# A change to a kernel

A Trainium2 kernel in raw Bass. Each change is traced through the code before it is run; then its result is given, and at the end why.

## The inputs

From the reference program:

~~~python
D_MODEL = 1024
BATCH = 1
SEQ = 512
DEPTH = 1
GRID_W = 64
HEAD_DIM = 64
A_HEADS = D_MODEL // (2 * HEAD_DIM)
A_KV_HEADS = A_HEADS // 4
A_WINDOW = 128
A_BLOCK = 128
B_HEADS = D_MODEL // (2 * HEAD_DIM)
B_KH_MAX = 8
B_KW = 16
D_FF = 4 * D_MODEL
EPS = 1e-6
A_WIDTH = A_HEADS * HEAD_DIM
A_KV_WIDTH = A_KV_HEADS * HEAD_DIM
B_WIDTH = B_HEADS * HEAD_DIM
IN_WIDTH = A_WIDTH + 2 * A_KV_WIDTH + 3 * B_WIDTH + 2 * D_MODEL
DEPTH_2 = 2
N_HEADS = D_MODEL // 128
QK_NOPE_DIM = 64
QK_ROPE_DIM = 32
QK_HEAD_DIM = QK_NOPE_DIM + QK_ROPE_DIM
V_HEAD_DIM = 64
ATTN_WIDTH = N_HEADS * V_HEAD_DIM
Q_LORA_RANK = D_MODEL // 4
KV_LORA_RANK = D_MODEL // 4
ROPE_THETA = 10000.0
Q_BLOCK = 128
FOURIER_WIDTH = D_MODEL // 2
FOURIER_GROUP_DIM = 128
N_FOURIER_GROUPS = FOURIER_WIDTH // FOURIER_GROUP_DIM
N_BRANCHES = 2
NORM_EPS = 1e-6
IN_WIDTH_2 = (Q_LORA_RANK + KV_LORA_RANK + QK_ROPE_DIM + ATTN_WIDTH
            + 2 * FOURIER_WIDTH + N_BRANCHES * D_MODEL)
def setup_inputs(seed=0):
    out = dict(first_inputs(seed))
    for name, value in second_inputs(seed + 1).items():
        if name != "x":
            out[name + "_2"] = value
    return out
def setup_inputs(seed=0):
    import zlib
    import numpy as np
    out = dict(_drawn_inputs(seed))
    spreads = {}
    factors = {'norm_mix': 8.0,
     'b_gate': 8.0,
     'sink': 8.0,
     'rpb': 6.852,
     'norm_mlp': 3.139,
     'norm_final': 2.822,
     'norm_g_2': 4.31,
     'q_latent_g_2': 8.0,
     'kv_latent_g_2': 8.0,
     'w_uq_2': 3.374,
     'q_head_g_2': 8.0,
     'k_head_g_2': 8.0,
     'b_merge_2': 8.0}
    for name, (base, spread) in spreads.items():
        noise = np.random.default_rng([zlib.crc32(name.encode()), seed]).standard_normal(out[name].shape)
        drawn = base * np.exp(spread * noise) if base else spread * noise
        out[name] = __import__('jax').numpy.asarray(drawn.astype(out[name].dtype))
    for name, factor in factors.items():
        out[name] = (out[name] * factor).astype(out[name].dtype)
    return out
~~~

## The kernel

This version passes the check below. Parts that the changes do not touch are left out, as marked.

~~~python
from contextlib import ExitStack
import numpy as np
import concourse.bass as bass
from concourse import mybir
F32 = mybir.dt.float32
F32R = mybir.dt.float32r
ALU = mybir.AluOpType
ACT = mybir.ActivationFunctionType
AX_X = mybir.AxisListType.X
P = 128
SEQ = 512
D = 1024
KT = D // P
TT = SEQ // P
HEADS = 8
HD = 64
# ... lines 17 to 24 left out
GRID_W = 64
KH, KW = 8, 16
# ... lines 27 to 34 left out
TAB_PAD = 64
TAB_H = (2 * KH - 1) * GRID_W
TAB = 8192
BLOCK = KW
HANG = KW // 2
WINDOW = 2 * BLOCK
B_KEYS = (slice(0, 2), slice(1, 3), slice(2, 4), slice(3, None, -3))
B_CHUNKS = ((0, 2), (1, 3), (1, 3), (2, 4))
B_BIAS = (0, 1, 1, 2)
BIAS_ROWS = HEADS * (2 * KH - 1)
RPB_COLUMNS = ((KW - 1 - HANG, 2 * KW - 1 - HANG), (0, 2 * KW - 1))
SLIDING = (((0, HANG - 1),), ((0, BLOCK),), ((HANG, BLOCK),))
RESTING = (((HANG - 1, BLOCK),), (), ((0, HANG),))
TABLE_DMAS = 6 + 2 + 6
J_IN, J_MERGE, J_OUT, J_MLP = 0, 9, 21, 25
QA_PIECES = 2 * HALF
QA_MORE = QA_PIECES - 2
# ... lines 52 to 59 stand in the diff
S_A, S_B, S_N2, S_NF, S_L, SL = 2, 34, 66, 68, 69, 36
U_A, U_B, U_L, UL = 0, 32, 64, 32
AHEAD = 3
LP_MERGE, LP_LAT, LP_HEAD = 0, 2 * KT, 2 * KT + 4
LP_N = LP_HEAD + 2 * QK
PASSES = ((0, 0), (0, 1), (1, 0))
FOURIER = (("dim", 0), ("dim", 1), ("seq", 0), ("dim", 2), ("seq", 1), ("turn", 0), ("dim", 3), ("seq", 2), ("turn", 1),
           ("seq", 3))
BRANCH_AT = {5: 2, 9: 3}
GATE_AT = 3
LOW_AT = {2: (1, 0), 4: (1, 1), 6: (1, 2), 7: (1, 3), 8: (2, 0), 10: (2, 1), 11: (2, 2), 12: (2, 3),
          15: (3, 0), 16: (3, 1), 18: (3, 2), 19: (3, 3)}
HEAD_SQUARES = ((0, 1), (2, 3), (4, 5), (6, 7), (), (), (), ())
# ... lines 73 to 97 left out
    def value(self):
        v = self.k
        for r, per in self.terms:
            v = r * per + v
        return v
# ... lines 103 to 106 left out
        K = Core()
        K.a, K.out = a, out
# ... lines 109 to 125 left out
def allocate(nc, ctx, K):
    def sb(name, shape, dt):
        return ctx.enter_context(nc.sbuf_tensor(name, shape, dt))
    def semaphore(name):
        return ctx.enter_context(nc.semaphore(name))
    K.lp_all = sb("lp_all", [P, LAYERS, LP_N], F32)
    K.r4 = sb("r4", [P, TT], F32)
    K.v4 = sb("v4", [P, TT], F32)
    K.d4 = sb("d4", [P, TT], F32)
    K.lat_v = sb("lat_v", [P, 2 * TT], F32)
    K.lat_d = sb("lat_d", [P, 2 * TT], F32)
    K.lat_r = sb("lat_r", [P, 2 * TT], F32)
    K.nm = sb("nm", [P, 4], F32)
    raw0 = (nc.sbuf_base + 31) // 32 * 32
    assert raw0 % 2048 == 0
    K.raw = sb("raw", [P, 2, SLAB], F32)
    K.w = sb("w", [P, 2, 2, SLAB], F32R)
    K.x = sb("x", [P, KT, SEQ], F32)
    K.gx = sb("gx", [P, 2, KT, SEQ], F32R)
    K.rstd = sb("rstd", [P, SEQ], F32)
    K.sumsq = sb("sumsq", [P, SEQ], F32)
    K.sq = sb("sq", [P, 2, SEQ], F32)
    K.t = sb("t", [P, 3, SEQ], F32)
# ... lines 149 to 153 left out
    K.ident = sb("ident", [P, P], F32)
    K.ones = sb("ones", [P, P], F32)
    K.rope = sb("rope", [P, TT, ROPE], F32)
    K.head_gain = sb("head_gain", [P, 2, 4], F32)
    K.lp = sb("lp", [P, LP_N], F32)
    K.hs = sb("hs", [P, 2, TT * HEADS], F32)
    K.hd_ = sb("hd_", [P, 2, TT * HEADS], F32)
    K.hr = sb("hr", [P, 2, TT * HEADS], F32)
    K.gains = sb("gains", [P, 4, KT], F32)
    K.norm_all = sb("norm_all", [P, LAYERS + 1, KT], F32)
    K.norm_next = sb("norm_next", [P, KT], F32)
    K.bg = sb("bg", [P, 2 * KT], F32)
    K.sink = sb("sink", [P, HEADS], F32)
    K.den = sb("den", [P, 4], F32)
    K.rden = sb("rden", [P, 4], F32)
    K.prior = sb("prior", [P, TT], F32)
    K.prior2 = sb("prior2", [P, TT], F32)
    K.zeros = sb("zeros", [P, 1], F32)
    K.spare = sb("spare", [P, 1], F32)
    K.unused = sb("unused", [P, 1], F32)
    def at(name, kb, shape, dt, start=None):
        off = (a0 if start is None else start) + kb * 1024
        return nc.alloc_sbuf_tensor_at(name, shape, dt, offset=int(off))
    pt0 = at("pt0", 0, [P, 2, TT, 2, P], F32R, p0)
    K.pt = {"L": [pt0, K.w[:, 0, 1, :].rearrange("p (q k e c) -> p q k e c", q=2, k=TT, e=2)]}
    K.pt["A"] = K.pt["B"] = [pt0, at("pt1", 0, [P, 2, TT, 2, P], F32R, raw0 + SLAB * 4)]
    K.hsq = at("hsq", 0, [P, 2, HEADS * QK], F32, p0)
    K.sraw = at("sraw", 0, [P, SCOL + SEQ], F32, p0)
    K.outside = at("outside", 6, [P, TAB // P], F32, p0)
    K.rt = at("rt", 6, [P, 2, 2 * P], F32, p0)
    K.qa = at("qa", 0, [P, 2, HALF, SEQ], F32R)
    K.qsa = at("qsa", 0, [P, 2, HALF, SEQ], F32R)
    K.ka = at("ka", 16, [P, 2, SEQ], F32R)
    K.ka1 = at("ka1", 0, [P, 2, SEQ], F32R, raw0)
    K.va = at("va", 20, [P, 2, TT, P], F32R)
    K.qb = at("qb", 24, [P, 2, HALF, SEQ], F32R)
    K.qsb = at("qsb", 24, [P, 2, HALF, SEQ], F32R)
    K.kvb = at("kvb", 40, [P, 2 * 2 * HALF * SEQ], F32R)
    K.kb1 = K.w[:, 0, :, :].rearrange("p h (t s) -> p h t s", t=HALF)
    n = 2 * HALF * SEQ
    K.kb = K.kvb[:, 0:n].rearrange("p (h t s) -> p h t s", h=2, t=HALF)
    K.vb = K.kvb[:, n:2 * n].rearrange("p (h t s) -> p h t s", h=2, t=TT)
# ... lines 196 to 201 stand in the diff
    K.xin = at("xin", 24, [P, TT, D], F32)
    K.xout = at("xout", 0, [P, TT, D], F32)
    K.v = at("v", 0, [P, 2, TT, SEQ], F32R)
    K.vp = at("vp", 0, [P, TT, HEADS, 2, HD], F32R)
    K.qk = at("qk", 16, [P, 2, TT, HEADS * QK], F32)
    K.ab = at("ab", 40, [P, 2, 2, TT, SCOL], F32R)
    K.qkh = K.ab[:, :, :, :, :].rearrange("p r h t s -> p (r h t s)").rearrange(
        "p (r q h s) -> p r q h s", r=2, q=2, h=2)
    K.u = at("u", 56, [P, 2, 4, SEQ], F32R)
    K.kpe = at("kpe", 78, [P, SEQ], F32)
    K.z = at("z", 72, [P, 4, SEQ], F32)
    K.sw = at("sw", 80, [P, 2, SCOL], F32R)
    K.alt = at("alt", 82, [P, SEQ], F32R)
    K.sig2 = at("sig2", 16, [P, 4, SEQ], F32)
    K.m2 = at("m2", 24, [P, 2, KT, SEQ], F32R)
    K.halves = at("halves", 0, [P, 2, SEQ], F32, raw0 + SLAB * 4)
    K.z_low = at("z_low", 4, [P, 2, SEQ], F32, raw0 + SLAB * 4)
    K.ab_last = at("ab_last", 0, [P, 2, TT, SCOL], F32R, p0)
    K.odd = at("odd", 0, [P, 2, SEQ // 2], F32, raw0)
    K.unfolded = at("unfolded", 2, [P, 2, SEQ], F32, raw0)
    K.last_halves = at("last_halves", 24, [P, 2, SEQ], F32)
    K.last_z_low = at("last_z_low", 28, [P, SEQ], F32)
    K.G = [ctx.enter_context(nc.psum_tensor(f"G{i}", [P, 512], F32)) for i in range(GB)]
    K.S = [ctx.enter_context(nc.psum_tensor(f"S{i}", [P, 512], F32)) for i in range(2)]
    K.T = [ctx.enter_context(nc.psum_tensor(f"T{i}", [P, 512], F32)) for i in range(2)]
    K.tabs = [nc.dram_tensor(f"bias_table{i}", (TAB,), F32).ap() for i in range(2)]
    K.rows = nc.dram_tensor("bias_rows", (3 * BLOCK * BIAS_ROWS * WINDOW,), F32).ap()
    K.x_in = [semaphore(f"x_in{i}") for i in range(4)]
    K.qa_in = [semaphore(f"qa_in{i}") for i in range(4)]
    K.qa_used = semaphore("qa_used")
    K.gain_full = semaphore("gain_full")
    K.gain0_ok = semaphore("gain0_ok")
    K.ident_in = semaphore("ident_in")
    K.gain_in = semaphore("gain_in")
    K.par_in = semaphore("par_in")
    K.ones_ok = semaphore("ones_ok")
    K.zero_ok = semaphore("zero_ok")
    K.tab_filled = semaphore("tab_filled")
    K.tab_in = semaphore("tab_in")
    K.w_hi = semaphore("w_hi")
    K.w_lo = semaphore("w_lo")
    K.group_in = semaphore("group_in")
    K.group_hi = semaphore("group_hi")
    K.group_lo = semaphore("group_lo")
    K.fold_ok = semaphore("fold_ok")
    K.va_full = semaphore("va_full")
    K.ka1_in = semaphore("ka1_in")
    K.ka_in = semaphore("ka_in")
    K.kb1_in = semaphore("kb1_in")
    K.kb_in = semaphore("kb_in")
    K.pt_zero = semaphore("pt_zero")
    K.tile_full = semaphore("tile_full")
    K.tile_out = semaphore("tile_out")
    K.split_hi = semaphore("split_hi")
    K.split_lo = semaphore("split_lo")
    K.s_full = semaphore("s_full")
    K.s_taken = semaphore("s_taken")
    K.sq_ok = semaphore("sq_ok")
    K.sum_ok = semaphore("sum_ok")
    K.gx_hi = semaphore("gx_hi")
    K.gx_lo = semaphore("gx_lo")
    K.stat_sqrt = semaphore("stat_sqrt")
    K.prior_ok = semaphore("prior_ok")
    K.prior_diag = semaphore("prior_diag")
    K.prior_full = semaphore("prior_full")
    K.prior_taken = semaphore("prior_taken")
    K.gain_ok = semaphore("gain_ok")
    K.next_ok = semaphore("next_ok")
    K.stat_rec = semaphore("stat_rec")
    K.stat_diag = semaphore("stat_diag")
    K.x_gain = semaphore("x_gain")
    K.x_fin = semaphore("x_fin")
    K.exp_ok = semaphore("exp_ok")
    K.rden_ok = semaphore("rden_ok")
    K.sink_ok = semaphore("sink_ok")
    K.probs_ok = semaphore("probs_ok")
    K.trans_full = semaphore("trans_full")
    K.pt_hi = semaphore("pt_hi")
    K.pt_lo = semaphore("pt_lo")
    K.pv_done = semaphore("pv_done")
    K.qk_hi = semaphore("qk_hi")
    K.sig_ok = semaphore("sig_ok")
    K.mix_ok = semaphore("mix_ok")
    K.up_sq = semaphore("up_sq")
    K.lp_ok = semaphore("lp_ok")
    K.lat_sq = semaphore("lat_sq")
    K.lat_sum = semaphore("lat_sum")
    K.lat_sqrt = semaphore("lat_sqrt")
    K.lat_rec = semaphore("lat_rec")
    K.k_out = semaphore("k_out")
    K.kpe_ok = semaphore("kpe_ok")
    K.kpe_full = semaphore("kpe_full")
    K.head_sq = semaphore("head_sq")
    K.head_red = semaphore("head_red")
    K.head_v = semaphore("head_v")
    K.head_sqrt = semaphore("head_sqrt")
    K.head_rec = semaphore("head_rec")
    K.head_scaled = semaphore("head_scaled")
    K.key_ok = semaphore("key_ok")
    K.rope_ok = semaphore("rope_ok")
    K.qk_ready = semaphore("qk_ready")
# ... lines 303 to 308 stand in the diff
    K.fz_ok = semaphore("fz_ok")
    K.low_ok = semaphore("low_ok")
    K.ab_hi = semaphore("ab_hi")
    K.w_in_sem = [semaphore(f"slab_in{i}") for i in range(2)]
    K.biasa_in = [semaphore(f"biasa_in{i}") for i in range(2)]
    K.biasb_in = [semaphore(f"biasb_in{i}") for i in range(2)]
    K.rows_in = semaphore("rows_in")
def in_tiles():
    tiles = [(1, t, "q", ("qa", t)) for t in range(HALF)]
    tiles += [(2, 1, "turn", ("va", 0)), (2, 0, "k", ("ka", 0))]
    tiles += [(3 + t // 2, t % 2, "q", ("qb", t)) for t in range(HALF)]
    tiles += [(5 + t // 2, t % 2, "turn", ("vb", t)) for t in range(HALF)]
    tiles += [(7 + t // 2, t % 2, "k", ("kb", t)) for t in range(HALF)]
# ... lines 322 to 337 left out
def in_halves(K, to, src):
    name, t = to
    q = {"qa": K.qsa, "qb": K.qsb}[name]
    for e in range(2):
        r, other = slice(e * HD, (e + 1) * HD), slice((1 - e) * HD, (2 - e) * HD)
        hi, lo = q[r, e, t, :], q[other, e, t, :]
        if name == "qb":
            hi, lo = blocks(hi)[:, ::-1, :, ::-1], blocks(lo)[:, ::-1, :, ::-1]
        yield hi, lo, in_shape(to, src[r, :])
def in_shape(to, ap):
    if to[0] in ("va", "vb"):
        return ap.rearrange("p (t c) -> p t c", t=TT)
    return grid(ap) if to[0] == "qb" else ap
# ... lines 351 to 356 left out
def in_places(to, t, g):
# ... lines 358 to 360 left out
    if to[0] == "vb":
        rows = g.rearrange("p (r c) -> p r c", r=KH)
        inner = rows[:, :, HANG:-HANG].rearrange("p r (b c) -> p r b c", c=BLOCK)
# ... lines 364 to 366 left out
class Heads:
    def __init__(self, K, kind, layer=0):
        self.kind, self.layer = kind, layer
        self.u0 = {"AB": Num(U_A), "L": Num(U_L, (layer, UL))}[kind]
        self.s0 = {"AB": Num(S_A), "L": Num(S_L + 4, (layer, SL))}[kind]
        self.g0 = {"AB": Num(G_A), "L": Num(G_L + 40, (layer, GL))}[kind]
        self.total = len(kind) * HEADS * TT
        self.scaled = Num(1, (layer, 1))
        self.qk0 = Num(0, (layer, 2 * HEADS))
        self.f0 = Num(F_L + 40, (layer, FL)) if kind == "L" else None
        self.K = K
    def where(self, n):
        h, i = n // TT % HEADS, n % TT
        lo, hi = {"A": (max(0, i - 1), min(TT, i + 2)), "B": B_CHUNKS[i], "L": (0, TT)}[self.at(n)]
        return h // 2, h % 2, i, lo, hi
    def at(self, n):
        return self.kind[n // (HEADS * TT)]
    def g_out(self, h):
        return self.g0 + (h if self.kind != "L" else (6 + 3 * h if h < HEADS - 2 else 2 * HEADS + h))
    def out_bank(self, h):
        return self.K.G[h % 2 if self.kind != "L" else self.g_out(h) % GB]
    def gates_at(self, n):
        return {"A": GATES_A, "B": GATES_B}[self.at(n)].get(n % (2 * TT), 0) if self.kind != "L" else 0
# ... lines 390 to 397 left out
    def last_of(self, n):
        return (n - 6) // TT if n >= 6 and n % TT == 2 else None
    def turned(self, n):
        h = n // TT + 2
        return h if self.kind == "L" and n % TT == TT - 1 and h < HEADS else None
    def rows(self, h, ap):
        return grid(ap) if self.at(h * TT) == "B" else ap.rearrange("p (i c) -> p i c", c=P)
    def in_order(self, h, ap):
        return blocks(ap)[:, ::-1, :, ::-1] if self.at(h * TT) == "B" else self.rows(h, ap)
# ... lines 407 to 416 left out
def program_sync(nc, sp, K):
    a = K.a
    def slab(j, pieces, pairs=None):
        sp.wait_ge(K.w_lo, (j - 1 + QA_MORE if (j - 3).k >= 0 else Num(HALF)).value())
        if pairs is not None:
# ... lines 422 to 442 left out
    def pair(wa, wb, c0, permuted):
        def cols(w):
            return w[:, c0] if not isinstance(c0, int) else w[:, c0:c0 + SCOL]
        def pieces(raw):
# ... lines 447 to 450 left out
            rows = cols(wa).rearrange("(e k p) n -> e p k n", e=2, p=HD)
            return [(dst[e * HD:(e + 1) * HD, 0:HALF, :], rows[e], 16) for e in range(2)] + [second]
        return pieces
    xs = a["x"][0].rearrange("(t p) d -> p t d", p=P)
    for i in range(4):
        c = slice(i * D // 4, (i + 1) * D // 4)
# ... lines 457 to 487 left out
    for i, (c0, c1) in enumerate(RPB_COLUMNS):
        rows = K.tabs[i][TAB_PAD:TAB_PAD + HEADS * TAB_H].rearrange("(r c) -> r c", c=GRID_W)
        sp.dma_start(rows[:, c0:c1], a["rpb"][0].rearrange("h r c -> (h r) c")[:, c0:c1]).then_inc(K.tab_in, 16)
    sp.wait_ge(K.tab_in, 32)
    def bias_table(v, o, c0, c1, y0, y1, tab, first, step):
        src = bass.AP(K.tabs[tab].tensor, TAB_PAD + first, [[step, c1 - c0], [GRID_W, BIAS_ROWS], [1, y1 - y0]])
        dst = bass.AP(K.rows.tensor, ((v * BLOCK + c0) * 2 + o) * BIAS_ROWS * BLOCK + y0,
# ... lines 495 to 504 left out
    def bias_rows(h):
        for v in range(3):
            src = bass.AP(K.rows.tensor, (v * 2 * BLOCK * BIAS_ROWS + h * (2 * KH - 1)) * BLOCK,
# ... lines 508 to 513 left out
    def doubled(keys, keys1, keys_in, keys1_in):
        for r in range(2):
            sp.dma_start(keys1[r * HD:(r + 1) * HD].bitcast(F32), keys[0:HD].bitcast(F32)).then_inc(keys1_in, 16)
        sp.wait_ge(keys1_in, 32)
        sp.dma_start(keys[0:HD].bitcast(F32), keys[HD:P].bitcast(F32)).then_inc(keys_in, 16)
    def kb_doubled(t):
        if t:
            sp.wait_ge(K.kb1_in, 32 * t)
            sp.dma_start(K.kb[0:HD, :, t - 1, :].bitcast(F32), K.kb[HD:P, :, t - 1, :].bitcast(F32)).then_inc(K.kb_in, 16)
        if t < HALF:
            for r in range(2):
                sp.dma_start(K.kb1[r * HD:(r + 1) * HD, :, t, :].bitcast(F32),
                             K.kb[0:HD, :, t, :].bitcast(F32)).then_inc(K.kb1_in, 16)
# ... lines 527 to 575 left out
    for l in range(LAYERS):
# ... lines 577 to 593 left out
        def z_halves(h):
            t, e, A = h // 2, h % 2, Heads(K, "L", l)
            r = slice(e * HD, (e + 1) * HD)
            sp.wait_ge(K.tile_out, (A.g_out(h) + 1).value())
# ... lines 598 to 600 left out
            for to, half in ((K.z[r, t, :], halves[0:HD, e, :]), (z_low[r, :], halves[HD:P, e, :])):
# ... lines 602 to 613 left out
    g_end = G_L + LAYERS * GL
# ... lines 615 to 618 left out
def program_pool(nc, pool, K):
# ... lines 620 to 627 left out
    def probabilities(A):
        for n in range(A.total):
            _, _, _, lo, hi = A.where(n)
            c = slice(A.first(n), A.first(n) + (hi - lo) * P)
            pool.wait_ge(K.rden_ok, (A.u0 + n + 1).value())
            p = K.t[:, n % 3, c]
            nc.gpsimd.tensor_tensor(p, p, K.rden[:, n % 4:n % 4 + 1].broadcast_to([P, (hi - lo) * P]),
                                    ALU.mult).then_inc(K.probs_ok, 1)
            if A.kind == "L" and n % TT == 1 and n // TT + 2 < HEADS:
                key_scaled(A.layer, n // TT + 2)
            if A.kind == "L" and n == GATE_AT:
                fourier_gated(A.layer, TT - 1)
            if A.kind == "L" and n in LOW_AT:
# ... lines 641 to 646 stand in the diff
                b = n - HEADS * TT
                if b == 1:
# ... lines 649 to 654 stand in the diff
    def clear_b(i):
        pool.wait_ge(K.pv_done, HEADS * TT // 2 - 1 + i)
        nc.gpsimd.memset(K.pt["B"][i][:, :, 3 * i, 1 - i, :].bitcast(F32), 0.0).then_inc(K.pt_zero, 1)
    def scaled_x(k):
        pool.wait_ge(K.prior_taken, 1)
        pool.wait_ge(K.x_gain, k + 1)
        nc.gpsimd.tensor_tensor(K.x[:, k, :], K.x[:, k, :], K.sumsq[:, :], ALU.mult).then_inc(K.x_fin, 1)
    def mixed(sig, h0, g0):
        for m in range(2):
            pool.wait_ge(K.tile_out, (g0 + 4 + 2 * m + 2).value())
            pool.wait_ge(K.split_lo, (h0 + m - 1).value())
            nc.gpsimd.tensor_tensor(K.t[:, m, :], sig[:, m, :], sig[:, 2 + m, :], ALU.add).then_inc(K.mix_ok, 1)
# ... lines 667 to 674 left out
    def rotate(l, q, i):
        half = ROPE // 2
        ts = slice(2 * i, 2 * i + 2)
# ... lines 678 to 691 left out
        nc.gpsimd.tensor_tensor(x1, x1, rb, ALU.subtract).then_inc(K.rope_ok, 1)
# ... lines 693 to 704 left out
    def fourier_gated(l, grp):
        if grp == 0:
            pool.wait_ge(K.pool_ok, Num(4, (l, 12)).value())
        pool.wait_ge(K.tile_out, Num(G_L + fourier_tile(grp, "seq"), (l, GL)).value())
        nc.gpsimd.tensor_tensor(K.z[:, grp, :], K.unfolded[:, grp % 2, :], K.z[:, grp, :], ALU.mult).then_inc(K.fz_ok, 1)
    def branch_low(l, grp, i):
        c, h = slice(i * P, (i + 1) * P), Num(H_L + 16 + grp, (l, HL))
        pool.wait_ge(K.split_hi, (h + 1).value())
        mm = nc.gpsimd.tensor_tensor(K.u[:, 1, grp, c], K.z[:, grp, c], K.u[:, 0, grp, c].bitcast(F32), ALU.subtract)
        if i == TT - 1:
            mm.then_inc(K.split_lo, 1)
    def slab_low(l, i):
        j = Num(J_L + 10, (l, JL))
        s, n = j % 2, SLAB // TT
        c = slice(i * n, (i + 1) * n)
# ... lines 720 to 724 left out
        nc.gpsimd.tensor_tensor(K.w[:, s, 1, c], K.raw[:, s, c], K.w[:, s, 0, c].bitcast(F32),
                                ALU.subtract).then_inc(K.w_lo if i == TT - 1 else K.low_ok, 1)
# ... lines 727 to 733 left out
    for i in range(4):
        mixed(K.sig1, Num(H_MERGE + 2 * i), Num(G_MERGE + 8 * i))
    sums(Num(1))
    for k in range(1, KT):
        for i, (total, square) in enumerate(((K.sumsq_f, K.sq_f), (K.sumsq, K.sq))):
# ... lines 739 to 742 left out
            nc.gpsimd.tensor_tensor(total[:, :], total[:, :], square[:, k % 2, :], ALU.add).then_inc(K.sum_ok, 1)
    for l in range(LAYERS):
        for i, (one, two) in enumerate(((K.sq[:, 0, :], K.sq[:, 1, :]), (K.hsq[:, 0, 0:SEQ], K.hsq[:, 1, 0:SEQ]))):
# ... lines 746 to 759 left out
        probabilities(Heads(K, "L", l))
# ... lines 761 to 771 left out
        for i in range(4):
            mixed(K.sig2, Num(H_L + 24 + 2 * i, (l, HL)), Num(G_L + 68 + 8 * i, (l, GL)))
# ... lines 774 to 780 left out
def program_act(nc, act, K):
# ... lines 782 to 784 left out
    def split(j, used, n=SLAB, cut=whole):
# ... lines 786 to 788 left out
        high = key_parts(K, j)[:, :, 0] if cut is key_part else cut(K.w[:, j % 2, 0, 0:n])
        nc.scalar.activation(high, cut(K.raw[:, j % 2, 0:n]), ACT.Copy).then_inc(K.w_hi, 1)
    def load_table(function):
        nc.scalar.activation(K.unused[:, :], K.ident[:, 0:1], function)
    def split_qa(k):
        j = k // HALF
        act.wait_ge(K.qa_in[k // 2], 16)
        nc.scalar.activation(qa_order(K.w[:, j, 0, :], k % HALF), qa_raw_order(K.raw[:, j, :], k % HALF),
                             ACT.Copy).then_inc(K.w_hi, 1)
    def norm_tile(norm, k, gains, ready):
# ... lines 799 to 803 left out
        nc.scalar.activation(K.gx[:, 0, k, :], K.x[:, k, :], ACT.Copy,
                             scale=gains[:, k:k + 1]).then_inc(K.gx_hi, 1)
    def final_tile(k, ready):
# ... lines 807 to 814 left out
        nc.scalar.activation(K.gx[:, 0, k, :], K.x[:, k, :], ACT.Copy,
# ... lines 816 to 819 left out
    def hi(dst, src):
        nc.scalar.activation(dst, src, ACT.Copy).then_inc(K.split_hi, 1)
    def qk_hi(A, h):
        for q in range(2):
            act.wait_ge(K.tile_full, A.f_qk(h, q).value())
            nc.scalar.activation(K.qkh[0:QK, 1 - h % 2, q, 0, :], K.G[(A.g_qk(h) + q) % GB][0:QK, :], ACT.Copy,
                                 scale=1.0 if q else K.head_gain[0:QK, 0, A.layer:A.layer + 1]).then_inc(K.qk_hi, 1)
    def attention(A, meanwhile=None, first=None, branch=None):
        U, S = A.u0, A.s0
        def exps(n):
            _, _, _, lo, hi_ = A.where(n)
            width = A.first(n) + (hi_ - lo) * P
            act.wait_ge(K.s_taken, (S + n + 1).value())
            if (U + n - 2).due():
                act.wait_ge(K.trans_full, (U + n - 2).value())
            nc.scalar.activation(K.t[:, n % 3, 0:width], K.sq[:, n % 2, 0:width], ACT.Exp, bias=K.nm[:, n % 4:n % 4 + 1],
                                 scale=-1.0, accum_out=K.den[:, n % 4:n % 4 + 1]).then_inc(K.exp_ok, 1)
        def out_hi(h):
            act.wait_ge(K.pv_done, A.pairs(2 * h + 1).value())
# ... lines 839 to 844 stand in the diff
            act.wait_ge(K.pv_done, A.pairs(2 * h + 1).value())
            moved = 2 * 16 * (A.layer * HALF + h // 2)
            if moved:
                act.wait_ge(K.z_in[h % 2], moved)
            nc.scalar.activation(out_halves(K, h // 2)[0][:, h % 2, :], A.out_bank(h)[:, :], ACT.Copy).then_inc(K.tile_out, 1)
        exps(0)
        if A.kind == "L":
            qk_hi(A, 1)
        exps(1)
        if A.kind == "L":
            first()
        if meanwhile is not None:
            exps(2)
        for n in range(A.total):
            if n == 1 and meanwhile is not None:
                meanwhile()
            if A.kind == "L" and n in BRANCH_AT:
                branch(BRANCH_AT[n])
            if A.turned(n) is not None:
                qk_hi(A, A.turned(n))
            if A.last_of(n) is not None:
                (half_out if A.kind == "L" else out_hi)(A.last_of(n))
            if n + 2 < A.total and (n or meanwhile is None):
# ... lines 868 to 873 left out
            nc.scalar.activation(K.pt[A.at(n)][m % 2][:, 0, lo:hi_, e, :],
                                 K.T[(U + n) % 2][:, 0:(hi_ - lo) * P].rearrange("p (k c) -> p k c", c=P),
                                 ACT.Copy).then_inc(K.pt_hi, 1)
        if A.kind == "L":
            half_out(A.total // TT - 1)
# ... lines 879 to 881 left out
        if A.kind != "L":
            out_hi(A.total // TT - 1)
    def sigmoid(dst, src, bias=0.0):
        nc.scalar.activation(dst, src, ACT.Sigmoid, bias=bias).then_inc(K.sig_ok, 1)
    def merge(sig, dst, bias, j, g, f, mix, pair_, first=None):
        for b in range(2):
            if (j + b - J_MERGE).due() or b:
                split(j + b + 1, f + 2 * b)
            if b == 0 and first is not None:
# ... lines 891 to 901 left out
    def square_of(k):
        act.wait_ge(K.tile_out, G_X + k + 1)
# ... lines 904 to 907 left out
    for k in range(KT):
        act.wait_ge(K.tile_full, F_X + k + 1)
        nc.scalar.activation(K.gx[:, 0, k, :], x_bank(K, k)[:, :], ACT.Copy,
# ... lines 911 to 915 left out
    def in_hi(k):
        _, _, form, to = IN_TILES[k]
        if form == "q":
            act.wait_ge(K.tile_out, Num(G_IN + k + 1).value())
            for high, _, src in in_halves(K, to, in_src(K, k)):
                part = nc.scalar.activation(high, src, ACT.Copy)
            part.then_inc(K.split_hi, 1)
        elif form == "turn":
            act.wait_ge(K.va_full, turns(k) + 1)
            hi(in_dest(K, to, 0), in_shape(to, K.T[turns(k) % 2][:, :]))
        else:
            act.wait_ge(K.tile_out, Num(G_IN + k + 1).value())
# ... lines 928 to 941 left out
    for i in range(4):
        merge(K.sig1, K.big, K.bg, Num(J_MERGE + 3 * i), Num(G_MERGE + 8 * i), Num(F_MERGE + 8 * i), Num(2 * i), i)
    load_table(ACT.Sqrt)
    for i in range(4):
        split(Num(J_OUT + i + 1), Num(F_OUT + 2 * i))
        for k in range(2 * i, 2 * i + 2):
            norm_tile(Num(1), k, K.gains[:, 1, :], Num(G_OUT + k + 1))
    stat(Num(1), Num(S_N2))
    def chunk(c, last=False):
        for i in range(8):
            split(Num(J_MLP + i + 1, (c, 8)), Num(F_MLP + 2 * i, (c, 16)))
            for k in range(2 * i, 2 * i + 2):
                if i < 4:
                    h = Num(H_MLP + k, (c, 8))
                    act.wait_ge(K.tile_out, Num(G_MLP + k + 1, (c, 16)).value())
# ... lines 957 to 959 left out
                elif last:
                    final_tile(k - KT, Num(G_MLP + k + 1, (c, 16)))
# ... lines 962 to 964 left out
    nc.scalar.activation(K.sw[:, 0, :], K.sraw[:, 0:SCOL], ACT.Copy).then_inc(K.group_hi, 1)
    nc.scalar.activation(K.alt[:, 0:SEQ // 2 + 1], K.sraw[:, SCOL:SCOL + SEQ // 2 + 1], ACT.Copy).then_inc(K.group_hi, 1)
# ... lines 967 to 969 left out
    for l in range(LAYERS):
        j, g, f, h, s = (Num(n, (l, per)) for n, per in ((J_L, JL), (G_L, GL), (F_L, FL), (H_L, HL), (S_L, SL)))
# ... lines 972 to 979 left out
        for k in range(4):
# ... lines 981 to 984 left out
            nc.scalar.activation(K.u[:, 0, k, :], K.t[:, k % 3, :], ACT.Copy,
# ... lines 986 to 991 left out
        for t in range(TT):
            for half in range(2):
                k = 2 * t + half
                act.wait_ge(K.tile_out, (g + 12 + k + 1).value())
                hi(K.vp[:, t, half * HALF:(half + 1) * HALF, 0, :],
                   K.t[:, k % 3, 0:SCOL].rearrange("p (h c) -> p h c", c=HD))
# ... lines 998 to 1025 left out
        def odd_part(grp):
# ... lines 1027 to 1030 left out
            nc.scalar.activation(K.odd[:, grp % 2, :], K.G[(g + n - 1) % GB][:, SEQ // 2:SEQ],
                                 ACT.Copy).then_inc(K.fq_ok, 1)
        gi, heads = 28, Heads(K, "L", l)
        for stage, grp in FOURIER:
            if (stage, grp) == ("seq", 0):
                split(j + 10, f + 28)
            if stage == "dim":
                if grp == TT - 1:
                    act.wait_ge(K.rope_ok, Num(24, (l, 24)).value())
                for half in range(2):
                    act.wait_ge(K.tile_full, (f + gi + 1).value())
                    c = ab_columns(half)
                    nc.scalar.activation(ab_of(K, grp)[:, 0, 2 * half:2 * half + 2, c],
                                         K.G[(g + gi) % GB][:, :].rearrange("p (t c) -> p t c", t=2)[:, :, c],
                                         ACT.Copy).then_inc(K.ab_hi, 1)
# ... lines 1046 to 1050 left out
            elif stage == "turn":
# ... lines 1052 to 1054 left out
            elif grp < TT - 1:
# ... lines 1056 to 1069 left out
        for i in range(4):
            merge(K.sig2, K.m2, K.lp[:, LP_MERGE:LP_MERGE + 2 * KT], j + 12 + 3 * i, g + 68 + 8 * i,
                  f + 60 + 8 * i, Num(KT + 2 * i, (l, KT)), i, (lambda: branch_hi(HALF - 1)) if i == 0 else None)
            for k in X_AT[i] if l == 0 else ():
                nc.scalar.activation(K.x[:, k, :], K.x[:, k, :], ACT.Copy,
# ... lines 1075 to 1082 left out
def program_vector(nc, dve, K):
    def split(j, n=SLAB, cut=whole):
# ... lines 1085 to 1087 left out
        if cut is key_part:
            high, low = [key_parts(K, j)[:, :, p] for p in range(2)]
        nc.vector.tensor_tensor(low, cut(K.raw[:, s, 0:n]), high.bitcast(F32), ALU.subtract).then_inc(K.w_lo, 1)
    def split_qa(k):
        j, i = divmod(k, HALF)
        dve.wait_ge(K.w_hi, k + 1)
        nc.vector.tensor_tensor(qa_order(K.w[:, j, 1, :], i), qa_raw_order(K.raw[:, j, :], i),
                                qa_order(K.w[:, j, 0, :], i).bitcast(F32), ALU.subtract).then_inc(K.w_lo, 1)
    def lo(dst, src, hi, h):
        dve.wait_ge(K.split_hi, (h + 1).value())
        nc.vector.tensor_tensor(dst, src, hi.bitcast(F32), ALU.subtract).then_inc(K.split_lo, 1)
    def lo_gain(dst, src, gain, hi, done):
        nc.vector.scalar_tensor_tensor(out=dst, in0=src, scalar=gain, in1=hi.bitcast(F32), op0=ALU.mult,
                                       op1=ALU.subtract).then_inc(done, 1)
# ... lines 1102 to 1126 left out
    def stat(norm, s, meanwhile=None):
        dve.wait_ge(K.s_full, (s + 1).value())
        nc.vector.tensor_scalar(K.v4[:, :], K.S[s % 2][:, 0:TT], 1.0 / D, EPS, ALU.mult, ALU.add).then_inc(K.s_taken, 1)
        if meanwhile is not None:
# ... lines 1131 to 1136 left out
    def spread(s, meanwhile=None):
        diagonal(K.sq[:, 0, :], K.r4[:, :], K.stat_diag)
        if meanwhile is not None:
# ... lines 1140 to 1172 left out
    def attention(A, first=None, second=None, third=None):
        U, S = A.u0, A.s0
        total = A.total
        def scores(n):
            h, kind = n // TT % HEADS, A.at(n)
            t, e, i, b0, b1 = A.where(n)
            c = slice(A.first(n), A.first(n) + (b1 - b0) * P)
# ... lines 1180 to 1188 left out
                if i < 2:
                    nc.vector.tensor_copy(K.sq[:, n % 2, 0:1], first)
            elif kind == "B":
                dve.wait_ge(K.biasb_in[h % 2], 3 * 16 * (h // 2 + 1))
                bias = K.biasb[:, h % 2, B_BIAS[i], :]
            else:
                bias = K.zeros[:, :].broadcast_to([P, SEQ])
                scale = K.hr[:, 0, i * HEADS + h:i * HEADS + h + 1]
            dve.wait_ge(K.s_full, (S + n + 1).value())
            nc.vector.tensor_tensor_reduce(K.sq[:, n % 2, c], K.S[(S + n) % 2][:, 0:(b1 - b0) * P], bias, scale, first,
                                           ALU.add, ALU.min, K.nm[:, n % 4:n % 4 + 1]).then_inc(K.s_taken, 1)
        def rden(n):
# ... lines 1201 to 1213 stand in the diff
            dve.wait_ge(K.pt_hi, (U + n + 1).value())
            nc.vector.tensor_tensor(K.pt[A.at(n)][m % 2][:, 1, b0:b1, e, :],
                                    K.T[(U + n) % 2][:, 0:(b1 - b0) * P].rearrange("p (k c) -> p k c", c=P),
                                    K.pt[A.at(n)][m % 2][:, 0, b0:b1, e, :].bitcast(F32), ALU.subtract).then_inc(K.pt_lo, 1)
        if A.kind == "L":
            dve.wait_ge(K.head_scaled, A.scaled.value())
        for n in range(AHEAD):
            if n == 2 and A.kind == "L":
                second()
                qk_lo(A, 1)
                rden(n - 1)
            scores(n)
            if n and (n == 1 or A.kind != "L"):
                rden(n - 1)
            if n == 0 and first is not None:
                first()
        if A.kind != "L":
            second()
        for n in range(total):
            if n == 2 and third is not None:
                third()
            if A.turned(n) is not None:
# ... lines 1236 to 1249 stand in the diff
                split(j + b + 1)
            if b == 0 and first is not None:
                first()
            for k in range(2):
                if b == 0:
                    if (mix + k - 1).due():
                        dve.wait_ge(K.mix_ok, (mix + k - 1).value())
                normed(sig[:, 2 * b + k, :], g + 2 * b + k, f + 2 * b + k)
        split(j + 3)
        for k in range(2):
            for b in range(2):
                n = 4 + 2 * k + b
# ... lines 1262 to 1275 left out
    def in_lo(k):
        _, _, form, to = IN_TILES[k]
        src = K.T[turns(k) % 2][:, :] if form == "turn" else in_src(K, k)
        if form == "q":
            dve.wait_ge(K.split_hi, H_IN + k + 1)
            for high, low, of in in_halves(K, to, src):
                part = nc.vector.tensor_tensor(low, of, high.bitcast(F32), ALU.subtract)
# ... lines 1283 to 1285 left out
    def in_normed(k):
# ... lines 1287 to 1289 left out
        normed(in_src(K, k), Num(G_IN + k), Num(F_IN + k), float(HD) ** -0.5 if form == "q" else 1.0, to)
# ... lines 1291 to 1314 left out
    for i in range(4):
        merge(K.sig1, K.big, Num(J_MERGE + 3 * i), Num(G_MERGE + 8 * i), Num(F_MERGE + 8 * i),
# ... lines 1317 to 1320 left out
    for i in range(4):
        split(Num(J_OUT + i + 1))
        for k in range(2 * i, 2 * i + 2):
            residual(k, Num(G_OUT + k), Num(F_OUT + k))
# ... lines 1325 to 1330 left out
    def chunk(c, last=False):
        def up_lo(k):
            lo(K.big[:, 1, k, :], K.sq[:, k % 2, :], K.big[:, 0, k, :], Num(H_MLP + k, (c, 8)))
        for i in range(8):
            for k in range(2 * i, 2 * i + 2):
                g, f = Num(G_MLP + k, (c, 16)), Num(F_MLP + k, (c, 16))
# ... lines 1337 to 1354 left out
    nc.vector.tensor_tensor(K.sw[:, 1, :], K.sraw[:, 0:SCOL], K.sw[:, 0, :].bitcast(F32),
                            ALU.subtract).then_inc(K.group_lo, 1)
# ... lines 1357 to 1361 left out
    for l in range(LAYERS):
        j, g, f, h, s = (Num(n, (l, per)) for n, per in ((J_L, JL), (G_L, GL), (F_L, FL), (H_L, HL), (S_L, SL)))
# ... lines 1364 to 1403 left out
        one, two = [half.unsqueeze(2).broadcast_to([P, TT, HEADS, ROPE]) for half in (halves[:, :, 0, :], second)]
# ... lines 1405 to 1407 left out
        def v_lo(i):
            t, heads = i // 2, slice(i % 2 * HALF, (i % 2 + 1) * HALF)
            lo(K.vp[:, t, heads, 1, :], K.t[:, i % 3, 0:SCOL].rearrange("p (h c) -> p h c", c=HD), K.vp[:, t, heads, 0, :],
# ... lines 1411 to 1428 left out
        def fold(k):
# ... lines 1430 to 1436 left out
            nc.vector.tensor_tensor(folded[:, half + 1:SEQ], u[:, 1:half], u[:, :half:-1],
                                    ALU.subtract).then_inc(K.fold_ok, 1)
# ... lines 1439 to 1479 left out
        def unfold(grp, of):
# ... lines 1481 to 1485 left out
            nc.vector.tensor_tensor(y[:, :half:-1], of[:, 1:half], q[:, 1:half], ALU.subtract)
            nc.vector.tensor_copy(y[:, 0::half], of[:, 0:half + 1:half]).then_inc(K.tile_out, 1)
        gi, ab, heads = 28, 0, Heads(K, "L", l)
        for stage, grp in FOURIER:
            if stage == "dim":
                for half in range(2):
# ... lines 1492 to 1495 left out
                    nc.vector.tensor_tensor(part[:, 1], psum(g + gi)[:, :].rearrange("p (t c) -> p t c", t=2)[:, :, c],
                                            part[:, 0].bitcast(F32), ALU.subtract).then_inc(K.tile_out, 1)
# ... lines 1498 to 1500 left out
            elif stage == "turn":
# ... lines 1502 to 1504 left out
            elif grp < TT - 2:
                unfold(grp, psum(g + gi)[:, :])
                gi += 1
            elif grp == TT - 2:
# ... lines 1509 to 1538 left out
    g, f = Num(G_L + LAYERS * GL), Num(F_L + LAYERS * FL)
# ... lines 1540 to 1542 left out
def program_pe(nc, pe, K):
    def product(bank, pairs, stop_sem):
        for i, (lhs, rhs) in enumerate(pairs):
            mm = nc.tensor.matmul(bank, lhs, rhs, start=(i == 0), stop=(i == len(pairs) - 1))
        if stop_sem is not None:
# ... lines 1548 to 1552 left out
    def fm(g, w, x, kts=KT, ready=None):
        b = bank(g)
        for k in range(kts):
            if ready is not None:
# ... lines 1557 to 1596 left out
    def attention(A, meanwhile=None, ahead=None):
        U, S = A.u0, A.s0
        total = A.total
        def scores(n):
            t, e, i, b0, b1 = A.where(n)
            h, kind = n // TT % HEADS, A.at(n)
            r = slice(e * HD, (e + 1) * HD)
            w = (b1 - b0) * P
            qs = slice(i * P, (i + 1) * P)
# ... lines 1606 to 1616 left out
            elif kind == "B":
# ... lines 1618 to 1628 left out
            _, _, _, b0, b1 = A.where(n)
            pe.wait_ge(K.probs_ok, (U + n + 1).value())
            if (U + n - 1).due():
                pe.wait_ge(K.pt_lo, (U + n - 1).value())
            for k in range(b1 - b0):
                c = A.first(n) + k * P
                mm = nc.tensor.transpose(K.T[(U + n) % 2][:, k * P:(k + 1) * P], K.t[:, n % 3, c:c + P], K.ident[:, :])
            mm.then_inc(K.trans_full, 1)
        def values(m):
            h = m // 2
            t, _, _, a0, a1 = A.where(2 * m)
            _, _, _, b0, b1 = A.where(2 * m + 1)
            kind, cleared = A.at(2 * m), m - HEADS * TT // 2
# ... lines 1642 to 1649 stand in the diff
                pe.wait_ge(K.pt_zero, m + 1)
            if kind == "B" and cleared < 2:
                pe.wait_ge(K.pt_zero, 2 + cleared + 1)
            if kind == "L":
                for k in range(TT):
                    for q in range(2):
                        mm = nc.tensor.matmul(out[:, :, :], K.vp[:, k, h, :, :].rearrange("p r c -> p (r c)"),
                                              K.pt[kind][m % 2][:, q, k, :, :], start=(k == q == 0), stop=(k == TT - 1 and q == 1))
                mm.then_inc(K.pv_done, 1)
                return
            for i, k in enumerate(range(a0, b1)):
                for p, q in PASSES:
                    v = {"A": lambda: K.va[:, p, k, :], "B": lambda: K.vb[:, p, (k + m % 2) % TT, t * P:(t + 1) * P]}[kind]()
# ... lines 1663 to 1668 left out
        if A.kind == "L":
            scores(2)
        done = 0
        for n in range(total):
            if n + AHEAD < total:
# ... lines 1674 to 1677 left out
            if n == total - 1 and A.kind != "L":
                gates(done, done + GATES_END[0])
                done += GATES_END[0]
            if n == total - 1 and ahead is not None:
# ... lines 1682 to 1685 left out
            if A.turned(n + 1) is not None:
                turn(A, A.turned(n + 1))
        if A.kind != "L":
            gates(done, done + GATES_END[1])
            done += GATES_END[1]
        if ahead is not None:
            ahead(*ZA_END)
        values(total // 2 - 1)
        if A.kind != "L":
            gates(done, GATE_TILES * KT * len(PASSES))
    def gates(n0, n1):
        for n in range(n0, n1):
            m, i = divmod(n, KT * len(PASSES))
            k, (p, q) = i // len(PASSES), PASSES[i % len(PASSES)]
            if i == 0:
                slab_ready(Num(J_MERGE))
                pe.wait_ge(K.tile_out, G_A - GB // 2 + 1 + m - GATE_TILES)
            mm = nc.tensor.matmul(K.G[(G_MERGE + m) % GB][:, :], wcol(Num(J_MERGE), m)(p, k), gx(q, k), start=(i == 0),
                                  stop=(i == KT * len(PASSES) - 1))
            if i == KT * len(PASSES) - 1:
                mm.then_inc(K.tile_full, 1)
    def merge(j, g, ya, yb, y_ready):
        for b in range(2):
            if not (j + b - J_MERGE).due():
# ... lines 1710 to 1715 stand in the diff
        for m in range(2):
            fm(g + 4 + 2 * m, wcol(j + 2, m), ya, HALF)
            fm(g + 5 + 2 * m, wcol(j + 2, m, HALF), yb, HALF)
    def eight(j, g, x, ready=None, norm=None):
        for i in range(4):
            slab_ready(j + i)
            for m in range(2):
                fm(g + 2 * i + m, wcol(j + i, m), x, ready=ready if i == m == 0 else None)
                if norm is not None and i == 0:
                    (stat_spread if m else stat_sum)(*norm)
    def x_turned(k):
        pe.wait_ge(K.x_in[k // 2], 16)
        if k >= 4:
            pe.wait_ge(K.tile_out, G_X + k - 3)
# ... lines 1730 to 1761 left out
    def in_turn(k):
        pe.wait_ge(K.tile_out, G_IN + k + 1)
# ... lines 1764 to 1767 left out
            mm = nc.tensor.transpose(K.T[turns(k) % 2][:, t * P:(t + 1) * P], K.t[:, k % 3, t * P:(t + 1) * P], K.ident[:, :])
        mm.then_inc(K.va_full, 1)
    def in_tile(k, between=None):
        j, m, _, _ = IN_TILES[k]
        slab_ready(Num(j))
        fm(Num(G_IN + k), wcol(Num(j), m), gx, ready=between)
        if IN_TILES[k - 1][2] == "turn":
            in_turn(k - 1)
    for k in range(HALF, len(IN_TILES) - 1):
        in_tile(k)
    pe.wait_ge(K.split_lo, H_IN + 1 + [t[3][0] for t in IN_TILES].index("ka"))
    def last_in_tile(block):
# ... lines 1780 to 1786 stand in the diff
    def big(part, k):
        return K.big[:, part, k, :]
    eight(Num(J_OUT), Num(G_OUT), big, split_ready(Num(H_MERGE)))
    def chunk(c, **first):
        eight(Num(J_MLP, (c, 8)), Num(G_MLP, (c, 16)), gx, **first)
        eight(Num(J_MLP + 4, (c, 8)), Num(G_MLP + 8, (c, 16)), big, split_ready(Num(H_MLP, (c, 8))))
    chunk(0, ready=norm_ready(Num(KT)), norm=(Num(1), Num(S_N2)))
    with pe.Fori(1, CHUNKS) as c:
        chunk(c)
    for l in range(LAYERS):
        j, g, f, h, s = (Num(n, (l, per)) for n, per in ((J_L, JL), (G_L, GL), (F_L, FL), (H_L, HL), (S_L, SL)))
        norm = Num(3, (l, 1))
# ... lines 1799 to 1814 left out
        keys, both = K.S[(s + 2) % 2], key_parts(K, j + 2)
# ... lines 1816 to 1850 left out
        def along_sequence(grp, tile):
# ... lines 1852 to 1859 left out
            for t in range(TT):
                even = t < TT // 2
                c, dst = (slice(0, half + 2), b[:, 0:half + 2]) if even else (slice(0, half), b[:, half:SEQ])
# ... lines 1863 to 1866 left out
        gi, heads = 28, Heads(K, "L", l)
        for stage, grp in FOURIER:
# ... lines 1869 to 1876 left out
            elif stage == "turn":
# ... lines 1878 to 1880 left out
            elif grp < TT - 1:
# ... lines 1882 to 1907 left out
    g = Num(G_L + LAYERS * GL)
# ... lines 1909 to 1915 left out
def ab_columns(half):
    return slice(0, SCOL) if half else slice(0, P)
# ... lines 1918 to 1974 left out
~~~

## The check

Each version is built for the chip and then run in the instruction-level simulator with its race detector on. The run must end, and the outputs must be finite and agree with the reference within bounds. A version can fail by a data race, a semaphore race, a deadlock, NaN or inf, wrong values, a read of memory that it has not written, or a refusal by the build. The simulator fills memory that was never written with NaN and refuses most reads of bytes that still belong to an earlier tile. The race detector takes semaphore waits and drains, with what follows from them, as order. Queue order serves between TensorE's matmuls and transposes, except in the row-tile case below; on another engine it does not order a compute instruction's write after an earlier compute instruction's read, whatever the distance. It also counts as data races, when nothing orders them, two engines on one PSUM bank and 32-partition quadrant, reads included; two matmuls from different row tiles of one tiling mode into one bank and quadrant; and two Pool instructions in which different Q7 cores both read or both write the same 16 partitions, the cores being counted from each operand's start partition. A wait on an engine's compute instruction covers its earlier compute instructions. Most reads of SBUF or PSUM bytes last written under another tensor's name are refused, padding included.

## Change 1, to the kernel above

~~~diff
--- before.py
+++ after.py
@@ -52,8 +52,8 @@
 WARM = 11
 J_L, JL = 57, 28
 J_END = J_L + LAYERS * JL
-G_X, G_IN, G_A, G_B, G_MERGE, G_OUT, G_MLP = 0, 8, 26, 34, 42, 74, 82
-G_L, GL = 146, 108
+G_X, G_IN, G_A, G_B, G_MERGE, G_OUT, G_MLP = 0, 8, 26, 26, 26, 58, 66
+G_L, GL = 130, 108
 F_X, F_IN, F_MERGE, F_OUT, F_MLP = 0, 8, 26, 58, 66
 F_L, FL = 130, 100
 H_IN, H_MERGE, H_MLP, H_L, HL = 0, 18, 26, 58, 32
@@ -196,6 +196,7 @@
     K.big = K.kvb[:, :].rearrange("p (h t s) -> p h t s", h=2, t=KT)
     K.biasa = at("biasa", 74, [P, 2, 3 * P], F32)
     K.biasb = at("biasb", 77, [P, 2, 3, KH * WINDOW], F32)
+    K.head_f = at("head_f", 72, [P, SEQ], F32)
     K.sig1 = at("sig1", 74, [P, 4, SEQ], F32)
     K.sumsq_f = at("sumsq_f", 0, [P, SEQ], F32)
     K.sq_f = at("sq_f", 2, [P, 2, SEQ], F32)
@@ -303,6 +304,8 @@
     K.pool_ok = semaphore("pool_ok")
     K.out_done = semaphore("out_done")
     K.y_hi = semaphore("y_hi")
+    K.y_all = semaphore("y_all")
+    K.y_lo = semaphore("y_lo")
     K.z_in = [semaphore(f"z_in{i}") for i in range(2)]
     K.z_sum = semaphore("z_sum")
     K.fq_ok = semaphore("fq_ok")
@@ -641,6 +644,8 @@
                 branch_low(A.layer, *LOW_AT[n])
             if A.kind == "L" and n in SUM_AT:
                 z_summed(A.layer, SUM_AT.index(n))
+            if A.kind != "L" and A.last_of(n) is not None:
+                out_low(A, A.last_of(n))
             if A.at(n) == "A" and n == 1:
                 clear_a()
             if A.at(n) == "B":
@@ -649,6 +654,15 @@
                     clear_b(0)
                 if b == 3:
                     clear_b(1)
+        if A.kind != "L":
+            out_low(A, A.total // TT - 1)
+    def out_low(A, h):
+        t, e = h % HEADS // 2, h % 2
+        r = slice(e * HD, (e + 1) * HD)
+        q = K.qa if A.at(h * TT) == "A" else K.qb
+        pool.wait_ge(K.y_hi, h + 1)
+        nc.gpsimd.tensor_tensor(A.rows(h, q[r, 1, t, :]), A.in_order(h, K.head_f[r, :]),
+                                A.rows(h, q[r, 0, t, :]).bitcast(F32), ALU.subtract).then_inc(K.y_lo, 1)
     def clear_a():
         pool.wait_ge(K.w_lo, J_MERGE + 1 + QA_MORE)
         nc.gpsimd.memset(K.pt["A"][1][:, :, 1, 1, :].bitcast(F32), 0.0).then_inc(K.pt_zero, 1)
@@ -839,6 +853,9 @@
             t, e = h % HEADS // 2, h % 2
             r = slice(e * HD, (e + 1) * HD)
             q = K.qa if A.at(h * TT) == "A" else K.qb
+            if h >= 2:
+                act.wait_ge(K.y_lo, h - 1)
+            nc.scalar.activation(K.head_f[r, :], A.out_bank(h)[r, :], ACT.Copy).then_inc(K.y_all, 1)
             nc.scalar.activation(A.rows(h, q[r, 0, t, :]), A.in_order(h, A.out_bank(h)[r, :]),
                                  ACT.Copy).then_inc(K.y_hi, 1)
         def half_out(h):
@@ -1201,13 +1218,6 @@
             c = slice(n % 4, n % 4 + 1)
             dve.wait_ge(K.exp_ok, (U + n + 1).value())
             nc.vector.reciprocal(K.rden[:, c], K.den[:, c]).then_inc(K.rden_ok, 1)
-        def out(h):
-            t, e = h % HEADS // 2, h % 2
-            r = slice(e * HD, (e + 1) * HD)
-            q = K.qa if A.at(h * TT) == "A" else K.qb
-            dve.wait_ge(K.y_hi, h + 1)
-            nc.vector.tensor_tensor(A.rows(h, q[r, 1, t, :]), A.in_order(h, A.out_bank(h)[r, :]),
-                                    A.rows(h, q[r, 0, t, :]).bitcast(F32), ALU.subtract).then_inc(K.tile_out, 1)
         def low(n):
             m, e = n // 2, n % 2
             _, _, _, b0, b1 = A.where(n)
@@ -1236,14 +1246,11 @@
                 qk_lo(A, A.turned(n))
             if n + AHEAD < total:
                 scores(n + AHEAD)
-            if A.kind != "L" and A.last_of(n) is not None:
-                out(A.last_of(n))
             if n + 2 < total:
                 rden(n + 2)
             low(n)
         if A.kind != "L":
             split(Num(J_MERGE + 1))
-            out(total // TT - 1)
     def merge(sig, dst, j, g, f, h, mix, sig0, pair_, first=None):
         for b in range(2):
             if (j + b - J_MERGE).due() or b:
@@ -1642,8 +1649,10 @@
             b = A.out_bank(h)
             if kind == "L" and m % 2 == 0:
                 bank(A.g_out(h))
+            elif m % 2 == 0 and h < 2:
+                pe.wait_ge(K.tile_out, G_A - 1 + h)
             elif m % 2 == 0:
-                pe.wait_ge(K.tile_out, A.g_out(h).value() - 1)
+                pe.wait_ge(K.y_hi, h - 1)
             out = b[:, m % 2 * 2 * P:(m % 2 + 1) * 2 * P].rearrange("p (e c) -> p e c", e=2)
             pe.wait_ge(K.pt_lo, (U + 2 * m + 2).value())
             if kind == "A" and m < 2:
@@ -1710,6 +1719,8 @@
                 continue
             slab_ready(j + b)
             for m in range(2):
+                if g.k == G_MERGE:
+                    pe.wait_ge(K.y_hi, 2 * HEADS - 1 + m)
                 fm(g + 2 * b + m, wcol(j + b, m), gx)
         slab_ready(j + 2)
         y_ready()
@@ -1780,7 +1791,7 @@
         in_tile(len(IN_TILES) - 1, lambda k: block(2) if k == HALF else None)
     attention(Heads(K, "AB"), last_in_tile)
     def heads_ready():
-        pe.wait_ge(K.tile_out, G_B + HEADS)
+        pe.wait_ge(K.y_lo, 2 * HEADS)
     for i in range(4):
         merge(Num(J_MERGE + 3 * i), Num(G_MERGE + 8 * i), lambda p, k: K.qa[:, p, k, :], lambda p, k: K.qb[:, p, k, :],
               heads_ready)
~~~

### Trace

1. The diff, hunk by hunk.
- Constants: G_B, G_MERGE go 34, 42 → 26, 26; G_OUT 74 → 58; G_MLP 82 → 66; G_L 146 → 130. All count `tile_out`, and G_MERGE, G_OUT, G_MLP and G_L also pick banks `K.G[g % GB]`.
- `head_f` [P, SEQ] F32, at kb 72 of the `a0` area.
- New semaphores `y_all`, `y_lo`.
- Pool `probabilities`: `out_low` at `last_of(n)` and after the loop; it waits `y_hi`, reads `head_f` and `q[r, 0, t]`, writes `q[r, 1, t]`, increments `y_lo`.
- ACT `out_hi`: waits `y_lo`, copies the bank to `head_f` (`y_all`), then the old high copy (`y_hi`).
- DVE: `out` and its two calls removed.
- PE `values`: bank wait on `tile_out` for h < 2, `y_hi` otherwise.
- PE `merge`: wait on `y_hi` when `g.k == G_MERGE`.
- `heads_ready`: waits `y_lo` ≥ 16.

2. Counts. For "AB", total = 2·8·4 = 64, so 16 heads. The removed `out` gave 16 increments of `tile_out`; G_MERGE, G_OUT, G_MLP and G_L each drop by 16. The bank shift of 16 leaves `g % GB` unchanged if GB divides 16. GB is left out; S and T take four of eight banks, so GB ≤ 4, and `merge` skipping b = 0 fits GB = 4. With GB = 4 the gate tiles m = 0, 1 use G[26 % 4] = G[2] and G[3], as with 42. `last_of` yields h = 0 at n = 6 up to h = 14 at n = 62; h = 15 follows the loop. Both `y_hi` and `y_lo` end at 16. The counts agree.

3. Space of `head_f`. 512·4 = 2048 bytes, kb 72 to 74. `kvb` runs from kb 40 over 2·2·4·512·4 = 32 KiB to kb 72; `biasa` and `sig1` start at 74. No overlap in layer AB. `z` at kb 72 belongs to the later layer, separated by the MLP, whose inputs follow `heads_ready` and so all Pool reads. Lines 149 to 153 hold no `at` call, as `at` is defined after them. The range is free.

4. Write then read of `head_f`. ACT writes `head_f[r, :]` under that name, all 512 columns, from PSUM, legal for ScalarE. Pool waits `y_hi ≥ h + 1`, the increment of the following ACT instruction; the check says a wait on an engine's compute instruction covers its earlier compute instructions, so the `y_all` copy is covered although nobody waits on `y_all`. Pool's operands are all SBUF. Reuse: h = 0 and h = 2 share rows 0..63; ACT waits `y_lo ≥ 1` at h = 2, `≥ 14` at h = 15 (covers h = 13). Ordered.

5. Output bank reuse. `out_bank(h)` = G[h % 2]. For h = 2, m = 4: PE waits `y_hi ≥ 1`, both ACT reads of G[0] for head 0. For h = 15: `y_hi ≥ 14`, head 13. For h = 0, 1: `tile_out ≥ 25`, `≥ 26`, the same values as the old `g_out(h) - 1`. ACT is now the only reader, behind `pv_done`. Closed.

6. Progress. PE `values(2h)` needs `out_hi(h-2)` at n = 4h − 2, earlier than the `pt_hi` it already needs. ACT at n = 4h + 6 needs Pool's `out_low(h-2)` at n = 4h − 2; Pool's `out_low(h)` follows its probability 4h + 6, whose exp ACT issued two trips earlier, and precedes probability 4h + 7, needed by ACT only after `out_hi(h)`. `out_hi(h)` needs `values(2h+1)`, which needs `pt_lo ≥ 4h + 4`, all earlier. No cycle.

7. Removed DVE waits. DVE loses `y_hi`. Its later `split(Num(J_MERGE + 1))` and `normed` have their own waits, partly left out. On the write side, `q[r, 1, t]` was read by PE scores of head 2t+1; Pool at n = 4h + 6 has waited `rden_ok` for that n, which follows scores up to 4h + 6 through `s_full`, `s_taken`, `exp_ok`. For even h, head h+1's last score 4h + 7 reads `qsa[:, e=1, ...]`. Does it read rows r, index 1? `in_halves` puts the low part of head e = 1 in `q[other, 1, t]`, rows 0..63, index 1: exactly what `out_low(h)` writes for e = 0.

8. That overlap followed. Even h, e.g. h = 0: Pool writes `qa[0:64, 1, 0, :]`, all columns, at n = 6. PE `scores(7)` reads the low part of head 1 there, columns 384..511. Pool knows `rden_ok ≥ 7` (score 6) and `y_hi ≥ 1`. ACT before `out_hi(0)` at n = 6 has issued `exps(7)` at n = 5 (`n + 2`; body left out but the condition matches), which waited `s_taken ≥ S + 8`, DVE `scores(7)`, itself behind `s_full` of PE `scores(7)`. `y_hi` comes after that wait, so the write is ordered. Independently, `pv_done` for `values(1)` covers earlier PE instructions, and PE issues `scores(n + AHEAD)` ahead: `values(1)` needs transpose 3, issued at n = 3 with score 6, and whether 7 precedes is left out. The ACT chain suffices.

9. Pool neighbours and Q7 cores. Before `out_low(h)` stands the in-place multiply on `t[:, n % 3]`, 128 partitions from partition 0: core k on partitions 16k. For e = 0 `out_low` starts at partition 0, cores 0..3 on partitions 0..63, the same mapping. For e = 1 every operand starts at 64; the check counts cores from the start partition, so cores 0..3 read and write partitions 64..127, while the multiply has cores 4..7 reading and writing those partitions. The check counts two unordered Pool instructions in which different cores both read or both write the same 16 partitions as a race. Is there an order? h = 1, n = 10: Pool issues probability 10, then waits `y_hi ≥ 2`. ACT's `out_hi(1)` stands before ACT's handling of n = 10; its waits cover `pv_done` pair 3, `y_lo` none, `trans_full` up to U + 9 from `exps(11)` and the transposes up to 9, thus probabilities up to 9. Nothing includes `probs_ok` for n = 10. The Trainium skill, GPSIMD Engine Reference, states consecutive Pool instructions are no barrier between cores. Afterwards probability 11 waits only `rden_ok ≥ 12`, which does not include `y_lo`; also unordered. The rule as worded names partitions, not bytes; the tensors differ (`t` against `head_f`, `qa`), which leaves some doubt whether byte overlap is also needed. The other printed Pool instructions all start at partition 0.

10. Merge wait. With g = 26 and b = 0 skipped, b = 1 uses tiles 28, 29, banks G[0], G[1], last read for heads 14 and 15. Waits: `y_hi ≥ 15` and `≥ 16`. Matches. `heads_ready` at `y_lo ≥ 16` covers every high and low part. The gate wait uses G_A only, unchanged.

11. Values: low = fp32 copy minus high, as before.

12. Weighing. Counts, banks, `head_f` reuse and progress all close. The open finding is step 9: at the first odd head, `out_low(1)` on partitions 64..127 runs unordered beside full-width Pool multiplies, on every schedule. The forecast is a data race between Q7 cores; a pass remains possible if the detector demands common bytes.

Verdict before the run: it fails with a data race (chance of passing: 36 in 100).

### Result

The version failed with a data race.

~~~text
RaceCondition: Serialization hazard (Pool instruction with Q7 core 4 reading SBUF partitions 64-79 then Pool instruction with Q7 core 0 reading SBUF partitions 64-79): the earlier instruction is Pool instruction #28 and engine Pool is only synchronized with Pool instructions through #27 when the current instruction issues; two Q7 cores both reading, or both writing, the same 16 SBUF partitions at the same time can corrupt data and hang the Pool engine (seen on trn2 hardware). Make the Pool engine wait for the earlier instruction's completion before it issues the current one.
Earlier instruction:
I-686 :  PL TensorTensor wait:S[rden_ok]>=11 out=[dt.float32@t_set+513:[[1536, 128], [1, 384]]] in=[dt.float32@t_set+513:[[1536, 128], [1, 384]], dt.float32@rden_set+2:[[4, 128], [0, 384]]] op=AluOpType.mult  update:S[probs_ok]++1
Current instruction:
I-688 :  PL TensorTensor wait:S[y_hi]>=2 out=[dt.float32r@qa_55_set+264192:[[4096, 64], [1, 512]]] in=[dt.float32@head_f_65_set+32768:[[512, 64], [1, 512]], dt.float32@qa_55_set+262144:[[4096, 64], [1, 512]]] op=AluOpType.subtract  update:S[y_lo]++1
~~~

## Trying a fix

Step 9 found this fault. Instruction #28, I-686, waits `rden_ok` for 11: probability n = 10. I-688 waits `y_hi` for 2: `out_low` of head 1, whose core 0 reads partitions 64-79. The patch adds completion waits before each odd head's subtraction and before the next Pool instruction.

~~~diff
--- before.py
+++ after.py
@@ -661,7 +661,11 @@
         r = slice(e * HD, (e + 1) * HD)
         q = K.qa if A.at(h * TT) == "A" else K.qb
+        if e:
+            pool.wait_ge(K.probs_ok, (A.u0 + min(TT * h + 7, A.total)).value())
         pool.wait_ge(K.y_hi, h + 1)
         nc.gpsimd.tensor_tensor(A.rows(h, q[r, 1, t, :]), A.in_order(h, K.head_f[r, :]),
                                 A.rows(h, q[r, 0, t, :]).bitcast(F32), ALU.subtract).then_inc(K.y_lo, 1)
+        if e:
+            pool.wait_ge(K.y_lo, h + 1)
     def clear_a():
         pool.wait_ge(K.w_lo, J_MERGE + 1 + QA_MORE)
~~~

Head 1 now waits `probs_ok` for 11, and head 15 for 64, exactly the multiplies already issued; those waits also cover the `clear_a` and `clear_b` memsets. The `y_lo` wait orders probability 11 and, after head 15, `mixed`. Both waits name work Pool has already issued, so they add no cycle. The remaining risk is a fault that the first one hid, such as a left-out wait that relied on the removed DVE instructions or on the old `tile_out` counts. Chance of passing: 77 in 100.

The patched version passed the check.

The pass confirms that ordering odd heads' `out_low` against Pool work on both sides removes the reported race, and no second fault showed; the patched version was not run on a chip. The patch cures the fault. It gives up overlap between Q7 cores around each odd head's subtraction. No run tested the `probs_ok` or `y_lo` wait alone. Leaving odd heads' subtraction on DVE would also keep these pairs off Pool, but would take back half the move; no run tried it.

## Why change 1 failed

The deciding rule comes from the check and the message: two Pool instructions in which different Q7 cores both read, or both write, the same 16 partitions need an order, whatever the tensors. Before the change the multiply had no such neighbour, since the subtraction ran on DVE.

The message reports corruption and hangs seen on trn2. The Trainium skill, GPSIMD Engine Reference, agrees that consecutive Pool instructions are no barrier. This kernel was not run on a chip.

The trace in hindsight. Step 9 decided it, and its open doubt is settled: common bytes are not needed, since the operands are different tensors.

Step 2 took GB = 4 from indirect evidence, with its line left out. Step 8 rested on the left-out call of `exps(n + 2)`, and steps 3 and 7 also leaned on left-out lines. The failing run stopped before it could test them all; the patched version keeps the counts, `head_f` and the writes at even h, and passed. The second hazard of step 9, `out_low(1)` against probability 11, was never reported by a run; the patched version orders it with the `y_lo` wait.

To carry over. When an operation on a partition slice moves to GPSIMD, check its start partition against every Pool instruction, before or after it, that no wait or drain orders against it. A slice starting at 64 beside a full-width instruction puts different Q7 cores on the same 16 partitions, even on different tensors. Where both read or both write those partitions, the two need an order, from a wait or an explicit drain, already there or new, or operands that put the same core on each partition.
